# A change to a kernel

A Trainium2 kernel in Tile. Each change is traced through the code before it is run; then its result is given, and at the end why.

## The inputs

From the reference program:

~~~python
D_MODEL = 1024
BATCH = 1
SEQ = 256
DEPTH = 1
D_MIX = 512
N_BRANCH = 3
GLA_HEADS = 4
GLA_DK = 64
GLA_DV = 128
GLA_RANK = 16
GLA_TAU = 16.0
GLA_CHUNK = 64
POOL_WINDOWS = (2, 4, 8, 16)
POOL_GROUPS = 4
POOL_GC = D_MIX // POOL_GROUPS
MOBA_HEADS = 8
MOBA_DH = D_MIX // MOBA_HEADS
MOBA_BLOCK = 256
MOBA_TOPK = 3
MOBA_QBLOCK = 128
D_FF = -(-8 * D_MODEL // (3 * 256)) * 256
EPS = 1e-6
NEG = -1e30
IN_SIZES = (GLA_HEADS * GLA_DK, GLA_HEADS * GLA_DK, GLA_HEADS * GLA_DV, GLA_RANK,
            GLA_HEADS * GLA_DV, D_MIX, D_MIX, D_MIX, D_MIX, N_BRANCH * D_MODEL)
D_IN = sum(IN_SIZES)
D_FF_2 = 2816
HEAD_DIM = 64
NSA_HEADS = 8
NSA_KV_GROUPS = 2
NSA_HPG = NSA_HEADS // NSA_KV_GROUPS
CMP_BLOCK = 32
CMP_STRIDE = 16
CMP_HIDDEN = 256
SEL_BLOCK = 64
SEL_TOP_N = 16
SEL_Q_BLOCK = 64
WINDOW = 512
WIN_Q_BLOCK = 128
FOX_HEADS = 8
FOX_Q_BLOCK = 128
MEM_LEN = 256
MEM_HEADS = 4
MEM_HEAD_DIM = D_MODEL // MEM_HEADS
NUM_BUCKETS = 32
MAX_DISTANCE = 128
RMS_EPS = 1e-6
def setup_inputs(seed=0):
    out = dict(first_inputs(seed))
    for name, value in second_inputs(seed + 1).items():
        if name != "x":
            out[name + "_2"] = value
    return out
def setup_inputs(seed=0):
    import zlib
    import numpy as np
    out = dict(_drawn_inputs(seed))
    spreads = {}
    factors = {'gla_b_g': 2.933,
     'ffn1_norm_2': 8.0,
     'mix_norm_2': 8.0,
     'cmp_pos_k_2': 8.0,
     'cmp_pos_v_2': 3.42,
     'mem_q_norm_2': 8.0,
     'mem_kv_norm_2': 8.0,
     'ffn2_norm_2': 23.991,
     'final_norm_2': 8.378}
    for name, (base, spread) in spreads.items():
        noise = np.random.default_rng([zlib.crc32(name.encode()), seed]).standard_normal(out[name].shape)
        drawn = base * np.exp(spread * noise) if base else spread * noise
        out[name] = __import__('jax').numpy.asarray(drawn.astype(out[name].dtype))
    for name, factor in factors.items():
        out[name] = (out[name] * factor).astype(out[name].dtype)
    return out
~~~

## The kernel

This version passes the check below. Parts that the changes do not touch are left out, as marked.

~~~python
from contextlib import ExitStack
import numpy as np
import concourse.bacc as bacc
import concourse.bass as bass
import concourse.tile as tile
from concourse import mybir
from concourse.bass_utils import run_bass_kernel_spmd
F32 = mybir.dt.float32
F32R = mybir.dt.float32r
U32 = mybir.dt.uint32
AF = mybir.ActivationFunctionType
OP = mybir.AluOpType
AX = mybir.AxisListType
PSUM = bass.MemoryType.PSUM
T = 256
D = 1024
KD = D // 128
# ... lines 18 to 20 left out
WT = 2080
WB = 7
GLA_SLOTS = (128, 1, 2, 4, 8, 16, 32, 64, 129)
NCMP = 15
# ... lines 25 to 30 left out
def shape_constants():
# ... lines 32 to 62 left out
    cols = np.concatenate([np.arange(128), np.arange(256)])[None, :]
# ... lines 64 to 67 left out
    y = np.arange(384)
    ohr = np.zeros((33, 384), f)
    dist = 255 - y
    ohr[t5_bucket(dist), y] = dist >= 0
    ohr[32] = np.where(dist < 0, NEG, 0)
    c["oh_tok"] = ohr
    xx = np.arange(512)
    dist = xx - 256
    ohb = np.zeros((33, 512), f)
    ohb[t5_bucket(dist), xx] = dist >= 0
    ohb[32] = np.where(dist < 0, NEG, 0)
    c["oh_cmp"] = ohb
    tt = (np.arange(2)[None, :, None] * 128 + p[:, None, None])
# ... lines 81 to 86 stand in the diff
    return c
def build(nc, tc, I, out, stop=None, taps=None):
    es = ExitStack()
    with es:
        _build(nc, tc, I, out, es, stop, taps or {})
def _build(nc, tc, I, out, es, stop, taps):
    P = lambda name, bufs=1, **kw: es.enter_context(tc.tile_pool(name=name, bufs=bufs, **kw))
    wp = P("w")
    cp = P("c")
    xp = P("x")
    hp = P("h")
    sm = P("s")
    pacc = P("pacc", space=PSUM)
    psc = P("psc", space=PSUM)
    dp = P("dram", space=bass.MemoryType.DRAM)
    mm = nc.tensor.matmul
    vec, act, pool = nc.vector, nc.scalar, nc.gpsimd
# ... lines 104 to 106 left out
    def dram2(x):
        return x[0] if len(x.shape) == 3 else x
    def bcast(x, n, off=0, parts=128):
        return bass.AP(tensor=x.tensor, offset=x.offset + off, ap=[[0, parts], [1, n]])
    ident = cp.tile([128, 128], F32, name="ident")
    half = cp.tile([128, 1], F32, name="half")
    one = cp.tile([128, 1], F32, name="one")
    vec.memset(half, -0.5)
# ... lines 115 to 132 stand in the diff
            m = na * b
            H = wp.tile([128, WT // 2], F32R, name="wh", tag="wh", bufs=WB)
            L = wp.tile([128, WT // 2], F32R, name="wl", tag="wl", bufs=WB)
            r = raw[:, a0 * b:a0 * b + m]
            views = [(H[:, :m], L[:, :m], r)]
            if pairs:
                hv, lv = [w[:, :m].rearrange("p (a j g d) -> p a j g d", a=na, j=4, g=2) for w in (H, L)]
                rv = r.rearrange("p (a g j d) -> p a g j d", a=na, g=2, j=4)
                views = [(hv[:, :, :, g], lv[:, :, :, g], rv[:, :, g]) for g in range(2)]
            for hv, lv, rv in views:
                act.activation(hv, rv, AF.Copy)
                vec.tensor_tensor(lv, rv, hv.bitcast(F32), op=OP.subtract)
            parts.append((a0, na, H[:, :m].rearrange("p (a b) -> p a b", a=na),
                          L[:, :m].rearrange("p (a b) -> p a b", a=na)))
        return parts
    def wsubs(w, c0, n, K=KD, pairs=False):
        w = dram2(w)
        ks = min(K, WT // n)
        if K % ks:
            ks = K // 2
        v = w.rearrange("(k p) n -> p k n", p=128)
        return [(k0 + a0, na, H, L) for k0 in range(0, K, ks)
                for a0, na, H, L in split(v[:, k0:k0 + ks, c0:c0 + n], ks, n, pairs)]
    def mm3(ps, lh, ll, rh, rl, first, last):
        mm(ps, lh, rh, start=first, stop=False)
        mm(ps, lh, rl, start=False, stop=False)
        mm(ps, ll, rh, start=False, stop=last)
    def acc(n=512):
        return pacc.tile([128, 512], F32, name="acc", tag="acc", bufs=4)
    def tok_half(subs, n, hT, t, off=0):
        ps = acc()
        hH, hL = hT
        tot = sum(s[1] for s in subs)
        ts = slice(t * 128, t * 128 + 128)
        for k0, ks, H, L in subs:
# ... lines 168 to 172 left out
    def tok(w, c0, n, hT, evac, K=KD, subs=None):
        subs = subs or wsubs(w, c0, n, K)
        for t in range(2):
            evac(t, tok_half(subs, n, hT, t))
        return subs
    def stat(subs, sel, hT):
        ps = acc()
        hH, hL = hT
        tot = sum(s[1] for s in subs)
        for k0, ks, H, L in subs:
            for k in range(ks):
                kk = k0 + k
                mm3(ps[:, :256], sel(H[:, k]), sel(L[:, k]), hH[:, kk, :], hL[:, kk, :], kk == 0, kk == tot - 1)
        return ps[:, :256]
    def cols(j):
        return lambda w: w[:, j * 128:j * 128 + 128]
# ... lines 189 to 192 left out
        pool.tensor_tensor(r2, r, half.to_broadcast([128, m]), op=OP.pow)
        return r2
    def hl_from(ps, H, L, scale=None):
        if scale is None:
            act.activation(H, ps, AF.Copy)
            vec.tensor_tensor(L, ps, H.bitcast(F32), op=OP.subtract)
        else:
            act.activation(H, ps, AF.Copy, scale=scale)
            vec.scalar_tensor_tensor(L, ps, scale, H.bitcast(F32), op0=OP.mult, op1=OP.subtract)
    def tp_bank():
        return psc.tile([128, 512], F32, name="tp", tag="tp", bufs=2)
    def transposed(src, t, H, L, k0=0, scale=None):
        n = src.shape[-1] // 128
# ... lines 206 to 215 stand in the diff
    def small_T(ap, n):
        return (ap.tile([128, 4, T], F32R, name="oH", tag="oT", bufs=n),
                ap.tile([128, 4, T], F32R, name="oL", tag="oT", bufs=n))
    def junk(shape, name):
        return sm.tile(shape, F32, name=name, tag="junk", bufs=3)
    def wide(name):
        return hp.tile([128, 2, D], F32, name=name, tag="h8", bufs=4)
    def norm_half(src, nw, t, hT):
        sq = junk([128, D], "sq")
        ss = sm.tile([128, 1], F32, name="ss", tag="ss", bufs=4)
        act.activation(sq, src, AF.Square, accum_out=ss)
        r = rstd_of(ss, D)
        y = junk([128, D], "y")
        vec.scalar_tensor_tensor(y, src, r, nw, op0=OP.mult, op1=OP.mult)
        transposed(y, t, hT[0], hT[1])
    def norm_hT(src, nw):
        hT = hT_tiles()
        for t in range(2):
            norm_half(src[:, t], nw, t, hT)
        return hT
    def post_norm(t, ps, nw):
        ss = sm.tile([128, 2], F32, name="ss2", tag="ss2", bufs=4)
        for c in range(2):
            jk = junk([128, 512], "jk")
            act.activation(jk, ps[c], AF.Square, accum_out=ss[:, c:c + 1])
        s1 = sm.tile([128, 1], F32, name="s1", tag="ss", bufs=4)
        vec.tensor_tensor(s1, ss[:, 0:1], ss[:, 1:2], op=OP.add)
        r = rstd_of(s1, D)
        y = junk([128, D], "py")
        for c in range(2):
            cs = slice(c * 512, c * 512 + 512)
            vec.scalar_tensor_tensor(y[:, cs], ps[c], r, nw[:, cs], op0=OP.mult, op1=OP.mult)
# ... lines 248 to 258 stand in the diff
                H = fp.tile([128, nk, T], F32R, name="pH%d" % c0)
                L = fp.tile([128, nk, T], F32R, name="pL%d" % c0)
                pT.append((H, L))
                sg = wsubs(wg, c0, n)
# ... lines 263 to 281 stand in the diff
            s0 = 0
            for gsz in groups:
                subs = [(2 * s + a0, na, H, L) for s in range(s0, s0 + gsz)
                        for a0, na, H, L in split(v[:, 2 * s:2 * s + 2, :], 2, D)]
                s0 += gsz
                for t in range(2):
                    ts = slice(t * 128, t * 128 + 128)
                    for c in range(2):
                        cs = slice(c * 512, c * 512 + 512)
                        for k0, ks, H, L in subs:
                            for k in range(ks):
                                kk = k0 + k
# ... lines 294 to 299 stand in the diff
        ps = [[None, None], [None, None]]
        subs = [wsubs(w, c * 512, 512) for c in range(2)]
        for c in range(2):
            for t in range(2):
                ps[t][c] = tok_half(subs[c], 512, hT, t)
        for t in range(2):
            post(t, ps[t])
    def add_half(scale):
        def post(t, ps):
            for c in range(2):
                cs = slice(c * 512, c * 512 + 512)
                vec.scalar_tensor_tensor(x[:, t, cs], ps[c], scale, x[:, t, cs], op0=OP.mult, op1=OP.add)
        return post
    def heads_attn(ap, q, k, v, bias, n=8):
        o = [acc(), acc()]
        sums = ap.tile([128, 2, 8], F32, name="sums", tag="sums", bufs=2)
        for h in range(n):
# ... lines 317 to 322 left out
            nm = ap.tile([128, 2], F32, name="nm", tag="nm", bufs=3)
# ... lines 324 to 327 left out
            tp = tp_bank()
# ... lines 329 to 338 left out
            mm(o[1][:, hs], pT[:, 256:384], v(1, h), start=False, stop=True)
        return o, sums
    def log_sigmoid(ap, z, n, tag):
        m = junk([128, 2, n], "lsm")
        vec.scalar_tensor_tensor(m, z, -1.0, z, op0=OP.mult, op1=OP.min)
        act.activation(m, m, AF.Exp)
        act.activation(m, m, AF.Ln, bias=one)
        vec.scalar_tensor_tensor(m, z, 0.0, m, op0=OP.min, op1=OP.subtract)
        return m
    def gated(ap, m, th, y, first):
        if first:
            vec.scalar_tensor_tensor(m, th, 1.0, y, op0=OP.add, op1=OP.mult)
# ... lines 351 to 357 stand in the diff
        with tc.tile_pool(name="b1", bufs=1) as ap, ExitStack() as gs:
            gp = gs.enter_context(tc.tile_pool(name="b1g", bufs=1))
            lev_f = wp.tile([128, WT], F32, name="levf", tag="raw", bufs=3)[:, :9 * 128]
            nc.gpsimd.dma_start(lev_f, I["levels"])
# ... lines 362 to 378 stand in the diff
            ps = stat(sub, cols(0), hT)
            vec.tensor_copy(g1[0:16], ps[0:16])
            z = junk([128, 2, 256], "z")
            for t in range(2):
                ps = psc.tile([128, 512], F32, name="lg", tag="tp", bufs=2)
                mm(ps[:, :256], g1[:, t * 128:t * 128 + 128], wg2, start=True, stop=True)
                act.activation(z[:, t], ps[:, :256], AF.Copy)
            g = log_sigmoid(gp, z, 256, "g")
            gH = gp.tile([128, 2, 256], F32R, name="gH")
            gL = gp.tile([128, 2, 256], F32R, name="gL")
            hl_from(g, gH, gL)
            gq = gp.tile([128, 2, T], F32, name="gq")
            gk = gp.tile([128, 2, T], F32, name="gk")
            sub = wsubs(w_in, 0, 512)
# ... lines 393 to 399 left out
            def ev(t, ps):
                act.activation(gv[:, t], ps, AF.Copy)
            tok(w_in, 512, 512, hT, ev)
            AT = gp.tile([128, 4, 3, 128], F32, name="AT")
            for j in range(2):
                f = wide("f").rearrange("p a (s t) -> p a s t", s=8)
                for t in range(2):
                    for c in range(2):
# ... lines 408 to 411 left out
                        act.activation(f[:, t, c * 4:c * 4 + 4].rearrange("p s t -> p (s t)"), ps, AF.Exp,
                                       scale=1.0 / 16.0)
# ... lines 414 to 419 left out
                for e in range(2):
                    h = 2 * j + e
                    rs = slice(e * 64, e * 64 + 64)
                    dg = psc.tile([128, 512], F32, name="dg", tag="sc", bufs=2)
                    for t in range(2):
                        ts = slice(t * 128, t * 128 + 128)
# ... lines 426 to 430 left out
                    for t in range(2):
                        lp = psc.tile([128, 512], F32, name="lp", tag="sc", bufs=2)
                        for i in range(7):
                            m = 1 << i
                            sl = i + (1 if t == 0 else 0)
                            up = f[rs, t, sl].rearrange("p (b u m) -> p b u m", u=2, m=m)[:, :, 1, :]
                            mm(lp[:, i * 64:i * 64 + 64], kf[rs, t, sl], up, start=True, stop=True)
# ... lines 438 to 442 left out
            sr = gp.tile([128, 2, 512], F32, name="sr")
            def ev(t, ps):
                th = junk([128, 512], "th")
                act.activation(th, ps, AF.Tanh, scale=0.5)
                vec.scalar_tensor_tensor(sr[:, t], th, 1.0, ps, op0=OP.add, op1=OP.mult)
# ... lines 448 to 454 stand in the diff
                    hs = slice(h * 128, h * 128 + 128)
                    if t == 0:
                        mm(o[:, hs], AT[:, h, 0], gv[:, 0, hs], start=True, stop=True)
                    else:
                        mm(o[:, hs], AT[:, h, 2], gv[:, 0, hs], start=True, stop=False)
                        mm(o[:, hs], AT[:, h, 1], gv[:, 1, hs], start=False, stop=True)
                sq = junk([128, 4, 128], "osq")
                act.activation(sq.rearrange("p h d -> p (h d)"), o, AF.Square)
                ss = gp.tile([128, 4], F32, name="gss", tag="gss", bufs=2)
                vec.tensor_reduce(ss, sq, axis=AX.X, op=OP.add)
                r = rstd_of(ss, 128, 4)
                ya = junk([128, 512], "ya")
                for h in range(4):
                    hs = slice(h * 128, h * 128 + 128)
                    vec.scalar_tensor_tensor(ya[:, hs], o[:, hs], r[:, h:h + 1], sr[:, t, hs], op0=OP.mult,
# ... lines 470 to 477 stand in the diff
            nc.gpsimd.dma_start(band, I["band"].rearrange("p (g n) -> p g n", g=4))
            nc.gpsimd.dma_start(pw, I["pool_w"][0].rearrange("g c d -> c g d"))
            psl = bp.tile([128, 4], F32, name="psl")
            with nc.allow_non_contiguous_dma("small vector"):
                nc.gpsimd.dma_start(psl, I["pool_scale"][0].rearrange("(g p) -> p g", p=128))
            u = junk([128, 2, 512], "u")
# ... lines 484 to 490 stand in the diff
                mm(ps[:, 0:256], u[:, 0, cs], band[:, g, 0:256], start=True, stop=False)
                mm(ps[:, 128:256], u[:, 1, cs], band[:, g, 256:384], start=False, stop=True)
                pg = junk([128, 256], "pg")
                vec.tensor_copy(pg, ps[:, 0:256])
                ps2 = psc.tile([128, 512], F32, name="pl2", tag="tp", bufs=2)
                mm(ps2[:, 0:256], pw[:, g], pg, start=True, stop=True)
                hl_from(ps2[:, 0:256], ob[0][:, g], ob[1][:, g], psl[:, g:g + 1])
            mq = bp.tile([128, 4, T], F32, name="mq")
            mk = bp.tile([128, 4, T], F32, name="mk")
            sub = wsubs(w_in, 2064, 512)
            for j in range(4):
                ps = stat(sub, cols(j), hT)
                act.activation(mq[:, j], ps, AF.Copy, scale=0.125)
            sub = wsubs(w_in, 2576, 512)
            for j in range(4):
                ps = stat(sub, cols(j), hT)
                vec.tensor_copy(mk[:, j], ps)
            mv = bp.tile([128, 2, 512], F32, name="mv")
            def ev(t, ps):
                act.activation(mv[:, t], ps, AF.Copy)
            tok(w_in, 3088, 512, hT, ev)
            def bias(h, s, sc):
                vec.scalar_tensor_tensor(s, dist, -(2.0 ** -(h + 1)), sc[:, :384], op0=OP.mult, op1=OP.add)
            rs = lambda h: slice((h % 2) * 64, (h % 2) * 64 + 64)
            o, sums = heads_attn(bp, lambda h: mq[rs(h), h // 2], lambda h: mk[rs(h), h // 2],
# ... lines 516 to 522 stand in the diff
                                  rc[:, t, :, None].to_broadcast([128, 8, 64]), op=OP.mult)
# ... lines 524 to 552 stand in the diff
            nc.gpsimd.dma_start(tb[0:32], I["rel_bias_table_2"])
            oht = junk([33, 384], "oht")
            nc.gpsimd.dma_start(oht, I["oh_tok"])
            ohc = junk([33, 512], "ohc")
            nc.gpsimd.dma_start(ohc, I["oh_cmp"])
            dr = dp.tile([8, 128, 384], F32, name="dr")
            db = dp.tile([8, 512], F32, name="db")
            for oh, n in ((oht, 384), (ohc, 512)):
                ps = tp_bank()
                mm(ps[0:8, :n], tb, oh, start=True, stop=True)
                rr = junk([8, 512], "rr")
                vec.tensor_copy(rr[:, :n], ps[0:8, :n])
                if n == 384:
# ... lines 566 to 572 stand in the diff
            for h in range(8):
                nc.gpsimd.dma_start(bT[h * 15:h * 15 + 15],
                                    bass.AP(tensor=db.tensor, offset=db.offset + h * 512 + 1,
                                            ap=[[16, NCMP], [1, 256]]))
# ... lines 577 to 579 left out
            for t in range(2):
                ps = tp_bank()
                mm(ps[:, 0:120], bT[:, t * 128:t * 128 + 128], flip, start=True, stop=True)
                vec.tensor_copy(bcm[:, t], ps[:, 0:120])
            cmask = bp.tile([128, 2, NCMP], F32, name="cmask")
            nc.gpsimd.dma_start(cmask, I["cmp_mask"].rearrange("p (t c) -> p t c", t=2))
            chead = bp.tile([120, 8], F32, name="chead")
            nc.gpsimd.dma_start(chead, I["cmp_head"])
            crep = bp.tile([NCMP, 120], F32, name="crep")
# ... lines 589 to 595 stand in the diff
                ps = stat(sub, cols(j), hT)
                pv = ps.rearrange("p (t r) -> p r t", r=2)
                vec.tensor_copy(kv2[0:64, 0], pv[0:64, 0])
                act.activation(tmp[0:64, 1], pv[0:64, 1], AF.Copy)
                act.activation(tmp[64:128, 0], pv[64:128, 0], AF.Copy)
                vec.tensor_copy(kv2[64:128, 1], pv[64:128, 1])
                nc.gpsimd.dma_start(kv2[64:128, 0], tmp[0:64, 1])
                nc.gpsimd.dma_start(kv2[0:64, 1], tmp[64:128, 0])
# ... lines 604 to 615 stand in the diff
            sub = wsubs(w, 0, 512, pairs=True)
            for j in range(4):
                ps = stat(sub, cols(j), hT)
                act.activation(qn[:, j], ps, AF.Copy, scale=0.125)
            sub = wsubs(w, 896, 408)
            kw_ = bp.tile([128, T], F32, name="kw_")
            vec.tensor_copy(kw_, stat(sub, cols(1), hT))
            vsw = bp.tile([128, 2, 384], F32, name="vsw")
            gth = bp.tile([128, 2, 24], F32, name="gth")
            def ev(t, ps):
                act.activation(vsw[:, t], ps[:, 0:384], AF.Copy)
                act.activation(gth[:, t], ps[:, 384:408], AF.Tanh, scale=0.5)
# ... lines 628 to 649 stand in the diff
                vec.tensor_tensor(h3, hx, hx, op=OP.mult)
                vec.tensor_scalar(h3, h3, 0.044715, 1.0, op0=OP.mult, op1=OP.add)
                vec.tensor_tensor(h3, h3, hx, op=OP.mult)
                act.activation(h3, h3, AF.Tanh, scale=float(np.sqrt(2.0 / np.pi)))
                vec.tensor_scalar(hx, hx, 0.5, None, op0=OP.mult)
                vec.scalar_tensor_tensor(hid.rearrange("p m g c -> p m (g c)"), h3, 1.0, hx, op0=OP.add, op1=OP.mult)
                ps = tp_bank()
                for g in range(2):
                    for m in range(2):
                        if nm == "k":
                            mm(ps[g * 64:g * 64 + 64, 0:NCMP], w2[:, m], hid[:, m, g], start=m == 0, stop=m == 1)
# ... lines 661 to 675 left out
            on = bp.tile([128, 2, 512], F32, name="on")
            h8 = lambda a: a.rearrange("p (h d) -> p h d", h=8)
            def combine(i, t, o, sums, first):
# ... lines 679 to 686 left out
                else:
                    tmp = junk([128, 512], "ctmp")
                    vec.tensor_tensor(h8(tmp), h8(o), fb, op=OP.mult)
                    pool.tensor_tensor(on[:, t], on[:, t], tmp, op=OP.add)
            for t in range(2):
                ts = slice(t * 128, t * 128 + 128)
# ... lines 693 to 709 left out
                tp = tp_bank()
# ... lines 711 to 714 left out
                mm(o, pcT, vbd.rearrange("p g j d -> p (g j d)"), start=True, stop=True)
                combine(0, t, o, sums, True)
                tap("cmp%d" % t, on[:, t])
            def bias(h, s, sc):
                vec.tensor_tensor(s[:, 0:128], sc[:, 0:128], Tz[:, h, 128:256], op=OP.add)
                vec.tensor_tensor(s[:, 128:384], sc[:, 128:384], Tz[:, h], op=OP.add)
            for i, (kk, v0) in enumerate(((ks_, 0), (kw_, 256))):
                o, sums = heads_attn(bp, lambda h: qn[grow(h), h % 4], lambda h: kk[grow(h)],
                                     lambda s, h: vsw[:, s, v0 + (h // 4) * 64:v0 + (h // 4) * 64 + 64], bias)
                for t in range(2):
                    combine(1 + i, t, o[t], sums[:, t], False)
            oa = small_T(ap, 4)
# ... lines 727 to 732 stand in the diff
            nc.gpsimd.dma_start(tri, I["tri"])
            causal = bp.tile([128, 128], F32, name="causal")
            nc.gpsimd.dma_start(causal, I["causal"])
            bfg = bp.tile([128, 8], F32, name="bfg")
            nc.gpsimd.dma_start(bfg, bcast(I["mix_b_forget_2"], 8))
            qf = bp.tile([128, 4, T], F32, name="qf")
            kf = bp.tile([128, 4, T], F32, name="kf2")
            vf = bp.tile([128, 2, 512], F32, name="vf")
            fz = bp.tile([128, 2, 8], F32, name="fz")
            sub = wsubs(w, 2328 + 260, 260)
            def ev(t, ps):
                act.activation(vf[:, t, 260:512], ps[:, 0:252], AF.Copy)
                vec.tensor_tensor(fz[:, t], ps[:, 252:260], bfg, op=OP.add)
# ... lines 746 to 766 left out
            def ev(t, ps):
                act.activation(vf[:, t, 0:260], ps[:, 0:260], AF.Copy)
            tok(w, 2328, 260, hT, ev)
            sub = wsubs(w, 1304, 512)
            for j in range(4):
                act.activation(qf[:, j], stat(sub, cols(j), hT), AF.Copy, scale=0.125)
            sub = wsubs(w, 1816, 512)
            for j in range(4):
                vec.tensor_copy(kf[:, j], stat(sub, cols(j), hT))
            def bias(h, s, sc):
                vec.scalar_tensor_tensor(s[:, 0:128], sc[:, 0:128], ct[:, 0, h:h + 1], fb[:, h, 0:128], op0=OP.add,
                                         op1=OP.add)
                vec.scalar_tensor_tensor(s[:, 128:384], sc[:, 128:384], ct[:, 1, h:h + 1], fb[:, h, 128:384],
                                         op0=OP.add, op1=OP.add)
            rs = lambda h: slice((h % 2) * 64, (h % 2) * 64 + 64)
            o, sums = heads_attn(bp, lambda h: qf[rs(h), h // 2], lambda h: kf[rs(h), h // 2],
                                 lambda s, h: vf[:, s, h * 64:h * 64 + 64], bias)
            rc = bp.tile([128, 2, 8], F32, name="rc2")
            vec.reciprocal(rc, sums)
            ob = small_T(ap, 4)
            for t in range(2):
                ym = junk([128, 512], "ym")
# ... lines 789 to 802 stand in the diff
                    def ev(t, ps):
                        gated(bp, mixed[:, t, c * 512:c * 512 + 512], ths[b, c][:, t], ps, b == 0)
                    tok(I[wn], c * 512, 512, oT, ev, K=4)
            mT = hT_tiles()
# ... lines 807 to 827 stand in the diff
                sub = wsubs(I["mem_w_q_2"], c * 512, 512)
                for j in range(4):
                    act.activation(qT[:, c * 4 + j], stat(sub, cols(j), hT), AF.Copy, scale=1.0 / 16.0)
            oT = hT_tiles()
            for h in range(4):
                sc = psc.tile([128, 512], F32, name="msc", tag="sc", bufs=2)
                sums = ap.tile([128, 2], F32, name="msum", tag="msum", bufs=2)
                nm = ap.tile([128, 2], F32, name="mnm", tag="mnm", bufs=2)
                p = ap.tile([128, 2, 256], F32, name="mp", tag="mp", bufs=2)
                for t in range(2):
                    ts = slice(t * 128, t * 128 + 128)
# ... lines 839 to 847 left out
                tp = tp_bank()
# ... lines 849 to 862 left out
    def final():
        nw = norm_w(I["final_norm_2"])
        for t in range(2):
            sq = junk([128, D], "sq")
            ss = sm.tile([128, 1], F32, name="ss", tag="ss", bufs=4)
            act.activation(sq, x[:, t], AF.Square, accum_out=ss)
            r = rstd_of(ss, D)
            y = junk([128, D], "y")
            vec.scalar_tensor_tensor(y, x[:, t], r, nw, op0=OP.mult, op1=OP.mult)
            nc.sync.dma_start(out[0, t * 128:t * 128 + 128], y)
    def dump():
        nc.sync.dma_start(out[0].rearrange("(h p) d -> p h d", p=128), x)
    block1_mixer()
    if stop == "mix1":
# ... lines 877 to 886 stand in the diff
    if stop == "mix2":
        return dump()
# ... lines 889 to 895 stand in the diff
    "w_branch_b", "w_branch_c", "w_out", "norm_mix_post", "norm_ffn_pre", "ffn_w_gate", "ffn_w_up", "ffn_w_down",
    "norm_ffn_post", "mem_2", "rel_bias_table_2", "ffn1_norm_2", "ffn1_w_gate_2", "ffn1_w_up_2", "ffn1_w_down_2",
    "mix_norm_2", "mix_w_in_2", "mix_b_forget_2", "cmp_pos_k_2", "cmp_pos_v_2", "cmp_k_w1_2", "cmp_k_w2_2",
    "cmp_v_w1_2", "cmp_v_w2_2", "w_up_nsa_2", "w_up_fox_2", "mix_w_out_2", "mem_q_norm_2", "mem_kv_norm_2",
    "mem_w_q_2", "mem_w_kv_2", "mem_w_o_2", "ffn2_norm_2", "ffn2_w_gate_2", "ffn2_w_up_2", "ffn2_w_down_2",
    "final_norm_2",
]
def kernel(**inputs):
    nc = bacc.Bacc("TRN2", target_bir_lowering=False, num_devices=1)
    arrays = {n: np.ascontiguousarray(inputs[n]) for n in _INS}
    arrays.update(shape_constants())
    I = {n: nc.dram_tensor("in_" + n, a.shape, mybir.dt.from_np(a.dtype), kind="ExternalInput").ap()
# ... lines 908 to 913 left out
~~~

## The check

Each version is built for the chip and then run in the instruction-level simulator with its race detector on. The run must end, and the outputs must be finite and agree with the reference within bounds. A version can fail by a data race, a semaphore race, a deadlock, NaN or inf, wrong values, a read of memory that it has not written, or a refusal by the build. The simulator fills memory that was never written with NaN and refuses most reads of bytes that still belong to an earlier tile. Tile gives a tile its slot at its first write; tiles of one tag take their slots in the order in which the code first writes them, while other ready work may be reordered; a deadlock over slots is found when the kernel is built. The race detector takes semaphore waits and drains, with what follows from them, as order. Queue order serves between TensorE's matmuls and transposes, except in the row-tile case below; on another engine it does not order a compute instruction's write after an earlier compute instruction's read, whatever the distance. It also counts as data races, when nothing orders them, two engines on one PSUM bank and 32-partition quadrant, reads included; two matmuls from different row tiles of one tiling mode into one bank and quadrant; and two Pool instructions in which different Q7 cores both read or both write the same 16 partitions, the cores being counted from each operand's start partition. A wait on an engine's compute instruction covers its earlier compute instructions. Most reads of SBUF or PSUM bytes last written under another tensor's name are refused, padding included.

## Change 1, to the kernel above

~~~diff
--- before.py
+++ after.py
@@ -81,6 +81,8 @@
     c["cmp_mask"] = (tt >= np.arange(NCMP)[None, None, :] * 16 + 31).astype(f).reshape(128, 2 * NCMP)
     hc = np.arange(8 * NCMP)
     c["cmp_head"] = (hc[:, None] // NCMP == np.arange(8)[None, :]).astype(f)
+    blk = np.arange(128)
+    c["cmp_sum"] = ((blk[:, None] % 32 == np.arange(32)[None, :]) & (blk[:, None] % 32 < 30)).astype(f)
     c["cmp_flip"] = ((hc[:, None] // NCMP == hc[None, :] // NCMP)
                      & (hc[:, None] % NCMP == NCMP - 1 - hc[None, :] % NCMP)).astype(f)
     c["cmp_rep"] = (np.arange(NCMP)[:, None] == hc[None, :] % NCMP).astype(f)
@@ -115,18 +117,24 @@
     vec.memset(one, 1.0)
     x = xp.tile([128, 2, D], F32, name="x")
     xin = I["x"][0].rearrange("(h p) d -> p h d", p=128)
-    nc.scalar.dma_start(x[:, 0], xin[:, 0])
-    nc.gpsimd.dma_start(x[:, 1], xin[:, 1])
-    def norm_w(src):
+    for t in range(2):
+        nc.sync.dma_start(x[:, t], xin[:, t])
+    def norm_w(src, eng=nc.gpsimd):
         t = sm.tile([128, D], F32, name="nw", tag="nw", bufs=2)
-        nc.gpsimd.dma_start(t, bcast(src, D))
+        eng.dma_start(t, bcast(src, D))
         return t
-    nw0 = norm_w(I["norm_mix_pre"])
-    nc.gpsimd.dma_start(ident, I["ident"])
+    nw0 = norm_w(I["norm_mix_pre"], nc.scalar)
+    nc.scalar.dma_start(ident, I["ident"])
     def split(src, a, b, pairs=False):
         n = a * b
         raw = wp.tile([128, WT], F32, name="raw", tag="raw", bufs=3)
-        nc.sync.dma_start(raw[:, :n].rearrange("p (a b) -> p a b", a=a), src)
+        rv = raw[:, :n].rearrange("p (a b) -> p a b", a=a)
+        if isinstance(src, list):
+            w = b // len(src)
+            for i, one_src in enumerate(src):
+                nc.sync.dma_start(rv[:, :, i * w:i * w + w], one_src)
+        else:
+            nc.sync.dma_start(rv, src)
         parts = []
         na = a if n <= WT // 2 else a // 2
         for a0 in range(0, a, na):
@@ -206,10 +214,12 @@
         for g in range(0, n, 4):
             tp = tp_bank()
             for k in range(4):
-                nc.tensor.transpose(tp[:, k * 128:k * 128 + 128], src[:, (g + k) * 128:(g + k + 1) * 128], ident)
+                last = nc.tensor.transpose(tp[:, k * 128:k * 128 + 128], src[:, (g + k) * 128:(g + k + 1) * 128],
+                                           ident)
             ts = slice(t * 128, t * 128 + 128)
             hl_from(tp.rearrange("p (k t) -> p k t", k=4), H[:, k0 + g:k0 + g + 4, ts], L[:, k0 + g:k0 + g + 4, ts],
                     scale)
+        return last
     def hT_tiles(k=KD):
         return (hp.tile([128, k, T], F32R, name="hH", tag="h8", bufs=4),
                 hp.tile([128, k, T], F32R, name="hL", tag="h8", bufs=4))
@@ -248,11 +258,17 @@
         for c in range(2):
             cs = slice(c * 512, c * 512 + 512)
             vec.tensor_tensor(x[:, t, cs], x[:, t, cs], y[:, cs], op=OP.add)
-    def ffn(src, nw, wg, wu, wd, post, then):
+    def ffn(src, nw, wg, wu, wd, post, fill=None):
         hT = norm_hT(src, nw)
         KF = FF // 128
         with tc.tile_pool(name="ffn", bufs=1) as fp:
+            if fill:
+                fill(fp)
             pT = []
+            late = []
+            def flush():
+                while late:
+                    late.pop(0)()
             for c0 in range(0, FF, 512):
                 n = min(512, FF - c0)
                 nk = n // 128
@@ -263,19 +279,22 @@
                 gs = []
                 for t in range(2):
                     ps = tok_half(sg, n, hT, t)
+                    flush()
                     g = fp.tile([128, 512], F32, name="g", tag="g", bufs=4)
                     act.activation(g[:, :n], ps[:, :n], AF.Silu)
                     gs.append(g)
                 su = wsubs(wu, c0, n)
                 for t in range(2):
                     ps = tok_half(su, n, hT, t)
-                    g = gs[t]
-                    vec.tensor_tensor(g[:, :n], g[:, :n], ps[:, :n], op=OP.mult)
-                    tp = tp_bank()
-                    for k in range(nk):
-                        nc.tensor.transpose(tp[:, k * 128:k * 128 + 128], g[:, k * 128:k * 128 + 128], ident)
-                    ts = slice(t * 128, t * 128 + 128)
-                    hl_from(tp[:, :n].rearrange("p (k t) -> p k t", k=nk), H[:, :, ts], L[:, :, ts])
+                    flush()
+                    vec.tensor_tensor(gs[t][:, :n], gs[t][:, :n], ps[:, :n], op=OP.mult)
+                    def tail(g=gs[t], t=t, n=n, nk=nk, H=H, L=L):
+                        tp = tp_bank()
+                        for k in range(nk):
+                            nc.tensor.transpose(tp[:, k * 128:k * 128 + 128], g[:, k * 128:k * 128 + 128], ident)
+                        ts = slice(t * 128, t * 128 + 128)
+                        hl_from(tp[:, :n].rearrange("p (k t) -> p k t", k=nk), H[:, :, ts], L[:, :, ts])
+                    late.append(tail)
             v = dram2(wd).rearrange("(k p) n -> p k n", p=128)
             accs = [[acc(), acc()] for t in range(2)]
             groups = [1] * 7 + [2, 2]
@@ -294,6 +313,7 @@
                                 pH, pL = pT[kk // 4]
                                 mm3(accs[t][c], pH[:, kk % 4, ts], pL[:, kk % 4, ts], H[:, k, cs], L[:, k, cs],
                                     kk == 0, kk == KF - 1)
+                    flush()
             for t in range(2):
                 post(t, accs[t])
     def out_proj(w, hT, post):
@@ -351,7 +371,7 @@
         else:
             tmp = junk([128, 512], "gtmp")
             vec.scalar_tensor_tensor(tmp, th, 1.0, y, op0=OP.add, op1=OP.mult)
-            pool.tensor_tensor(m, m, tmp, op=OP.add)
+            return pool.tensor_tensor(m, m, tmp, op=OP.add)
     def block1_mixer():
         hT = norm_hT(x, nw0)
         w_in = I["w_in"]
@@ -362,17 +382,15 @@
             lev = gp.tile([128, 9 * 128], F32R, name="lev")
             lmask = gp.tile([128, 7, 64], F32, name="lmask")
             nc.gpsimd.dma_start(lmask, I["level_mask"].rearrange("p (l n) -> p l n", l=7))
-            wg2 = ap.tile([33, 256], F32, name="wg2")
+            wg2 = gp.tile([33, 256], F32, name="wg2")
             vec.memset(wg2, 0.0)
             nc.gpsimd.dma_start(wg2[0:16], I["gla_w_g2"][0])
             nc.gpsimd.dma_start(wg2[32:33], I["gla_b_g"])
-            g1 = ap.tile([33, T], F32, name="g1")
+            g1 = gp.tile([33, T], F32, name="g1")
             vec.memset(g1, 0.0)
             vec.memset(g1[32:33], 1.0)
-            gnw = ap.tile([128, 128], F32, name="gnw")
+            gnw = gp.tile([128, 128], F32, name="gnw")
             nc.gpsimd.dma_start(gnw, bcast(I["gla_norm"], 128))
-            dist = ap.tile([128, 384], F32, name="dist")
-            nc.gpsimd.dma_start(dist, I["dist"])
             act.activation(lev, lev_f, AF.Copy)
             pool.tensor_scalar(gnw, gnw, 0.5, None, op0=OP.mult)
             sub = wsubs(w_in, 1024, 128)
@@ -448,7 +466,7 @@
                 srv = sr[:, t].rearrange("p (h d) -> p h d", h=4)
                 pool.tensor_tensor(srv, srv, gnw[:, None, :].to_broadcast([128, 4, 128]), op=OP.mult)
             tok(w_in, 1040, 512, hT, ev)
-            oa = small_T(ap, 6)
+            oa = small_T(ap, 2)
             for t in range(2):
                 o = acc()
                 for h in range(4):
@@ -470,8 +488,19 @@
                                              op1=OP.mult)
                 transposed(ya, t, oa[0], oa[1])
                 tap("gla%d" % t, ya)
+            ths = {}
+            def gates(bs, c):
+                for b in bs:
+                    th = ap.tile([128, 2, 512], F32, name="gth%d%d" % (b, c), tag="gth", bufs=4)
+                    ths[b, c] = th
+                    def ev(t, ps):
+                        act.activation(th[:, t], ps, AF.Tanh, scale=0.5)
+                    tok(w_in, 3600 + b * D + c * 512, 512, hT, ev)
+            gates([1, 0, 2], 0)
             gs.close()
             bp = gs.enter_context(tc.tile_pool(name="b1m", bufs=1))
+            dist = bp.tile([128, 384], F32, name="dist")
+            nc.gpsimd.dma_start(dist, I["dist"])
             braw = wp.tile([128, WT], F32, name="band", tag="raw", bufs=3)
             band = braw[:, :1536].rearrange("p (g n) -> p g n", g=4)
             pw = braw[:, 1536:2048].rearrange("p (g n) -> p g n", g=4)
@@ -484,7 +513,7 @@
             def ev(t, ps):
                 act.activation(u[:, t], ps, AF.Copy)
             tok(w_in, 1552, 512, hT, ev)
-            ob = small_T(ap, 6)
+            ob = small_T(bp, 4)
             for g in range(4):
                 cs = slice(g * 128, g * 128 + 128)
                 ps = psc.tile([128, 512], F32, name="pl", tag="tp", bufs=2)
@@ -516,7 +545,7 @@
                                  lambda s, h: mv[:, s, h * 64:h * 64 + 64], bias)
             rc = bp.tile([128, 2, 8], F32, name="rc")
             vec.reciprocal(rc, sums)
-            oc = small_T(ap, 6)
+            oc = small_T(bp, 4)
             for t in range(2):
                 ym = junk([128, 512], "ym")
                 vec.tensor_tensor(ym.rearrange("p (h d) -> p h d", h=8), o[t].rearrange("p (h d) -> p h d", h=8),
@@ -524,29 +553,36 @@
                 transposed(ym, t, oc[0], oc[1])
                 tap("moba%d" % t, ym)
             mixed = wide("mixed")
-            for c in range(2):
-                ths = {}
-                for b in range(3):
-                    th = bp.tile([128, 2, 512], F32, name="gth%d%d" % (b, c), tag="gth", bufs=4)
-                    ths[b] = th
-                    def ev(t, ps):
-                        act.activation(th[:, t], ps, AF.Tanh, scale=0.5)
-                    tok(w_in, 3600 + b * D + c * 512, 512, hT, ev)
-                for b, (wn, oT) in enumerate((("w_branch_b", ob), ("w_branch_a", oa), ("w_branch_c", oc))):
-                    gi = (1, 0, 2)[b]
-                    def ev(t, ps):
-                        gated(bp, mixed[:, t, c * 512:c * 512 + 512], ths[gi][:, t], ps, b == 0)
-                    tok(I[wn], c * 512, 512, oT, ev, K=4)
+            last_add = []
+            def branch(b, c):
+                wn, oT = (("w_branch_a", oa), ("w_branch_b", ob), ("w_branch_c", oc))[b]
+                th = ths[b, c]
+                def ev(t, ps):
+                    last_add.append(gated(bp, mixed[:, t, c * 512:c * 512 + 512], th[:, t], ps, b == 1))
+                tok(I[wn], c * 512, 512, oT, ev, K=4)
+            gates([1], 1)
+            branch(1, 0)
+            gates([0], 1)
+            branch(0, 0)
+            gates([2], 1)
+            branch(1, 1)
+            branch(0, 1)
+            branch(2, 0)
+            branch(2, 1)
             mT = hT_tiles()
             for t in range(2):
-                transposed(mixed[:, t], t, mT[0], mT[1], scale=0.5)
+                last = transposed(mixed[:, t], t, mT[0], mT[1], scale=0.5)
                 tap("mixed%d" % t, mixed[:, t])
+            with tc.issue_after(last.ins), tc.issue_after(last_add[-1].ins):
+                mem_norm()
             nw = norm_w(I["norm_mix_post"])
             out_proj(I["w_out"], mT, lambda t, ps: post_norm(t, ps, nw))
     def block2_mixer():
         hT = norm_hT(x, norm_w(I["mix_norm_2"]))
         w = I["mix_w_in_2"]
         with tc.tile_pool(name="b2", bufs=1) as ap, ExitStack() as gs:
+            with tc.tile_pool(name="b2v", bufs=1) as vp:
+                mem_v(vp)
             bp = gs.enter_context(tc.tile_pool(name="b2n", bufs=1))
             tb = bp.tile([33, 8], F32, name="tb")
             vec.memset(tb, 1.0)
@@ -566,7 +602,7 @@
                     nc.gpsimd.dma_start(dr, rr[:, None, :n].to_broadcast([8, 128, n]))
                 else:
                     nc.gpsimd.dma_start(db, rr)
-            Tz = bp.tile([128, 8, 256], F32, name="Tz")
+            Tz = wide("Tz").rearrange("p a (b n) -> p (a b) n", n=256)
             nc.gpsimd.dma_start(Tz, bass.AP(tensor=dr.tensor, offset=dr.offset + 127,
                                             ap=[[383, 128], [128 * 384, 8], [1, 256]]))
             bT = junk([120, 256], "bT")
@@ -589,7 +625,11 @@
             nc.gpsimd.dma_start(crep, I["cmp_rep"])
             kvs = {}
             sub = wsubs(w, 512, 384)
-            xq = {}
+            sel = bp.tile([128, 32], F32, name="sel")
+            nc.gpsimd.dma_start(sel, I["cmp_sum"])
+            X = hp.tile([128, 16, 128], F32R, name="X", tag="h8", bufs=4)
+            act.activation(X.rearrange("p i (a n) -> p i a n", n=32)[:, :, :, 30:32],
+                           sel[:, 0:1, None, None].to_broadcast([128, 16, 4, 2]), AF.Copy, scale=0.0)
             for j, nm in enumerate(("k", "v")):
                 kv2 = bp.tile([128, 2, 128], F32, name="kv2" + nm)
                 tmp = junk([128, 2, 128], "kvt" + nm)
@@ -604,12 +644,15 @@
                 pos = bp.tile([128, 16], F32, name="pos" + nm)
                 with nc.allow_non_contiguous_dma("small table"):
                     nc.gpsimd.dma_start(pos, I["cmp_pos_%s_2" % nm][0].rearrange("(i r) d -> (r d) i", r=2))
-                xk = bp.tile([128, 16, 2, NCMP], F32, name="xk" + nm)
+                xk = bp.tile([128, 16, 2, NCMP], F32, name="xk", tag="xk", bufs=1)
                 for g in range(2):
                     src = bass.AP(tensor=kv2.tensor, offset=kv2[:, g].offset,
                                   ap=[list(kv2.ap[0]), [1, 16], [8, NCMP]])
                     vec.tensor_tensor(xk[:, :, g], src, pos[:, :, None].to_broadcast([128, 16, NCMP]), op=OP.add)
-                xq[nm] = xk
+                e0 = 64 if nm == "v" else 0
+                xkf = xk.rearrange("p i g c -> p i (g c)")
+                act.activation(X[:, :, e0:e0 + 30], xkf, AF.Copy)
+                vec.tensor_tensor(X[:, :, e0 + 32:e0 + 62], xkf, X[:, :, e0:e0 + 30].bitcast(F32), op=OP.subtract)
             ks_ = bp.tile([128, T], F32, name="ks_")
             vec.tensor_copy(ks_, stat(sub, cols(2), hT))
             qn = bp.tile([128, 4, T], F32, name="qn")
@@ -628,22 +671,25 @@
             tok(w, 896, 408, hT, ev, subs=sub)
             kc = bp.tile([128, NCMP], F32, name="kc")
             vc = bp.tile([NCMP, 128], F32, name="vc")
-            for nm in ("k", "v"):
+            w1 = [dram2(I["cmp_%s_w1_2" % nm]).rearrange("(i p) n -> p i n", p=128) for nm in ("k", "v")]
+            hps = acc()
+            for i0 in range(0, 16, 4):
+                for k0, ks, H, L in split([w[:, i0:i0 + 4] for w in w1], 4, 512):
+                    for k in range(ks):
+                        i = i0 + k0 + k
+                        mm(hps, X[:, i], H[:, k], start=i == 0, stop=False)
+                        mm(hps, X[:, i], L[:, k], start=False, stop=i == 15)
+            hsb = junk([128, 512], "hsb")
+            act.activation(hsb, hps, AF.Copy)
+            for n, nm in enumerate(("k", "v")):
                 hid = bp.tile([128, 2, 2, NCMP], F32, name="hid", tag="hid", bufs=2)
-                w1 = dram2(I["cmp_%s_w1_2" % nm]).rearrange("(i p) n -> p i n", p=128)
-                raws = []
-                for i0 in (0, 8):
-                    raw = wp.tile([128, WT], F32, name="raw1", tag="raw", bufs=3)
-                    rv = raw[:, :2048].rearrange("p (a b) -> p a b", a=8)
-                    nc.sync.dma_start(rv, w1[:, i0:i0 + 8])
-                    raws.append(rv)
                 w2 = bp.tile([128, 2, 64], F32, name="w2", tag="w2", bufs=2)
                 nc.gpsimd.dma_start(w2, dram2(I["cmp_%s_w2_2" % nm]).rearrange("(k p) n -> p k n", p=128))
                 ps = tp_bank()
+                rs = slice(n * 64, n * 64 + 64)
                 for m in range(2):
-                    for i in range(16):
-                        mm(ps[:, m * 32:m * 32 + 30], raws[i // 8][:, i % 8, m * 128:m * 128 + 128],
-                           xq[nm][:, i].rearrange("p g c -> p (g c)"), start=i == 0, stop=i == 15)
+                    c0 = n * 256 + m * 128
+                    mm(ps[:, m * 32:m * 32 + 32], hsb[rs, c0:c0 + 128], sel[rs], start=True, stop=True)
                 hx = bp.tile([128, 2, 30], F32, name="hx", tag="hx", bufs=2)
                 vec.tensor_copy(hx, ps[:, 0:64].rearrange("p (m n) -> p m n", m=2)[:, :, 0:30])
                 h3 = bp.tile([128, 2, 30], F32, name="h3", tag="hx3", bufs=2)
@@ -727,6 +773,14 @@
             for t in range(2):
                 transposed(on[:, t], t, oa[0], oa[1])
                 tap("nsa%d" % t, on[:, t])
+            ths = {}
+            for b in range(2):
+                for c in range(2):
+                    th = ap.tile([128, 2, 512], F32, name="g2th%d%d" % (b, c), tag="gth", bufs=4)
+                    ths[b, c] = th
+                    def ev(t, ps):
+                        act.activation(th[:, t], ps, AF.Tanh, scale=0.5)
+                    tok(w, 2848 + b * D + c * 512, 512, hT, ev)
             gs.close()
             bp = gs.enter_context(tc.tile_pool(name="b2f", bufs=1))
             tri = bp.tile([128, 256], F32, name="tri")
@@ -789,14 +843,6 @@
                 vec.tensor_tensor(h8(ym), h8(o[t]), rc[:, t, :, None].to_broadcast([128, 8, 64]), op=OP.mult)
                 transposed(ym, t, ob[0], ob[1])
                 tap("fox%d" % t, ym)
-            ths = {}
-            for b in range(2):
-                for c in range(2):
-                    th = bp.tile([128, 2, 512], F32, name="g2th%d%d" % (b, c), tag="gth", bufs=4)
-                    ths[b, c] = th
-                    def ev(t, ps):
-                        act.activation(th[:, t], ps, AF.Tanh, scale=0.5)
-                    tok(w, 2848 + b * D + c * 512, 512, hT, ev)
             mixed = wide("mixed")
             for b, (wn, oT) in enumerate((("w_up_nsa_2", oa), ("w_up_fox_2", ob))):
                 for c in range(2):
@@ -807,21 +853,37 @@
             for t in range(2):
                 transposed(mixed[:, t], t, mT[0], mT[1], scale=0.5)
             out_proj(I["mix_w_out_2"], mT, add_half(1.0))
+    mkv = dp.tile([128, 2, 8, T], F32, name="mkv")
+    mnT = []
+    def mem_norm():
+        nw = norm_w(I["mem_kv_norm_2"])
+        mnT.extend(hT_tiles())
+        for t in range(2):
+            mt = junk([128, D], "memx")
+            nc.gpsimd.dma_start(mt, I["mem_2"][0, t * 128:t * 128 + 128])
+            norm_half(mt, nw, t, mnT)
+    def mem_k(c):
+        def fill(fp):
+            for u in range(2):
+                sub = wsubs(I["mem_w_kv_2"], c * 512 + u * 256, 256)
+                for j in range(2):
+                    sp = fp.tile([128, T], F32, name="sp", tag="sp", bufs=2)
+                    act.activation(sp, stat(sub, cols(j), mnT), AF.Copy)
+                    nc.gpsimd.dma_start(mkv[:, 0, c * 4 + u * 2 + j], sp)
+        return fill
+    def mem_v(fp):
+        for u in range(4):
+            def ev(t, ps):
+                sp = fp.tile([128, T], F32, name="sp", tag="sp", bufs=2)
+                act.activation(sp, ps[:, :T], AF.Copy)
+                nc.gpsimd.dma_start(mkv[:, 1, t * 4 + u], sp)
+            tok(I["mem_w_kv_2"], D + u * 256, 256, mnT, ev)
     def mem_attn():
         with tc.tile_pool(name="mem", bufs=1) as ap:
-            mt = ap.tile([128, 2, D], F32, name="memx")
-            nc.gpsimd.dma_start(mt, I["mem_2"][0].rearrange("(h p) d -> p h d", p=128))
-            mnT = norm_hT(mt, norm_w(I["mem_kv_norm_2"]))
-            kT = ap.tile([128, 8, T], F32, name="mkT")
-            for c in range(2):
-                sub = wsubs(I["mem_w_kv_2"], c * 512, 512)
-                for j in range(4):
-                    act.activation(kT[:, c * 4 + j], stat(sub, cols(j), mnT), AF.Copy)
-            v = ap.tile([128, 2, D], F32, name="mv2")
-            for c in range(2):
-                def ev(t, ps):
-                    act.activation(v[:, t, c * 512:c * 512 + 512], ps, AF.Copy)
-                tok(I["mem_w_kv_2"], D + c * 512, 512, mnT, ev)
+            kv = ap.tile([128, 2, 8, T], F32, name="mkvs")
+            nc.gpsimd.dma_start(kv, mkv)
+            kT = kv[:, 0]
+            v = kv[:, 1].rearrange("p (t k) d -> p t (k d)", t=2)
             hT = norm_hT(x, norm_w(I["mem_q_norm_2"]))
             qT = ap.tile([128, 8, T], F32, name="mqT")
             for c in range(2):
@@ -877,10 +939,10 @@
         return dump()
     nwp = norm_w(I["norm_ffn_post"])
     ffn(x, norm_w(I["norm_ffn_pre"]), I["ffn_w_gate"], I["ffn_w_up"], I["ffn_w_down"],
-        lambda t, ps: post_norm(t, ps, nwp), None)
+        lambda t, ps: post_norm(t, ps, nwp), mem_k(0))
     if stop == "ffn":
         return dump()
-    ffn(x, norm_w(I["ffn1_norm_2"]), I["ffn1_w_gate_2"], I["ffn1_w_up_2"], I["ffn1_w_down_2"], add_half(0.5), None)
+    ffn(x, norm_w(I["ffn1_norm_2"]), I["ffn1_w_gate_2"], I["ffn1_w_up_2"], I["ffn1_w_down_2"], add_half(0.5), mem_k(1))
     if stop == "ffn1":
         return dump()
     block2_mixer()
@@ -889,7 +951,7 @@
     mem_attn()
     if stop == "mem":
         return dump()
-    ffn(x, norm_w(I["ffn2_norm_2"]), I["ffn2_w_gate_2"], I["ffn2_w_up_2"], I["ffn2_w_down_2"], add_half(0.5), None)
+    ffn(x, norm_w(I["ffn2_norm_2"]), I["ffn2_w_gate_2"], I["ffn2_w_up_2"], I["ffn2_w_down_2"], add_half(0.5))
     final()
 _INS = [
     "x", "norm_mix_pre", "w_in", "gla_w_g2", "gla_b_g", "gla_norm", "pool_w", "pool_scale", "w_branch_a",
~~~

### Trace

1. Hunks in order.
 - `cmp_sum`: new [128,32] constant.
 - x, `nw0` and `ident` loads move to the sync and scalar queues.
 - `split` accepts a list of sources (tag raw).
 - `transposed` returns its last transpose.
 - `ffn`: `fill(fp)`, deferred `tail` closures with `flush()` (tags g, tp, acc).
 - `gated` returns the Pool add.
 - block 1: `wg2`, `g1`, `gnw` go to gp and `dist` to b1m; `oa` has 2 slots; `ob`, `oc` sit in bp with 4; `gth` moves to ap; branches are reordered; `mem_norm` runs under `issue_after`.
 - block 2: `mem_v`; `Tz` and `X` in tag h8; one `xk` slot; joined k/v first layer through `hps`, `hsb`, `sel`; gates earlier, in ap.
 - `mkv` in DRAM replaces on-chip memory k/v; `mem_attn` reads it back.

2. `cmp_sum`. Entry (p, j) is 1 when p%32 == j and j < 30. Row 5 and row 37 both select column 5; rows 30, 31, 62, 63 are zero. `arrays.update(shape_constants())` makes it an input, so `I["cmp_sum"]` exists.

3. Loads. `nc.scalar.dma_start(ident, ...)` casts nothing, so HWDGE is legal. Both x halves are written before `norm_hT(x, nw0)`, and Tile generates the waits.

4. `split` with a list: a=4, b=512, n=2048 ≤ 2080. The part width w is 256 and the destinations are columns 0:256 and 256:512, each [128,4,256]. Then na=2 and m=1024 ≤ 1040. Does the new name `rv` harm later code? It is only rebound in the views after the DMA; `w` in the comprehensions is local. Closed.

5. `ffn` deferral. In c0=0, t=0: `late` is empty and g0 is written; t=1 gives g1. For su t=0 the product goes in g0 and a tail is queued. At su t=1 the flush runs g0's tail, then g1's is queued. At c0=512, sg t=0, the flush runs g1's tail before a third g is written. At most 4 g slots are live. The default arguments bind g, t, n, nk, H, L. Last trip: n=256, nk=2; its t=1 tail is left after the loop. `flush()` stands in the t loop after the c loop, so it runs after group 0, t=0. That group reads kk=0,1, from pT[0]; pT[5] is first read at kk=20. Written in time. The four accs use acc banks while the tail uses a tp bank. No cycle.

6. `fill`. `mem_k(c)`: u=0,1 and j=0,1 write chunk c*4+u*2+j from columns c*512+u*256+j*128. For c=1, u=1, j=1 this is chunk 7, column 896. `wsubs` with n=256 takes ks=8, and split uses na=4. `sp` has two 1 KiB slots, each freed by its DMA. Space in ffn: wp 83200, hp 32768, x 8192, nw 8192, junk 12288, ident 512 give 145152; pH/pL 45056, g 8192, sp 2048 give 200448, plus small tiles, below about 212,800.

7. h8 slots (4, each 8192 B). Block 1 end: hT 2 and mixed 1. mT takes the fourth and one hT slot, since the last hT reader, `gates([2], 1)`, stands earlier. `mnT` takes the other hT slot and mixed's slot after its transposes. The next ffn's hT takes mT's after out_proj. Through both ffns: hT 2, mnT 2. In block 2: hT 2, mnT 2, and `mem_v` is mnT's last reader. Then `Tz` and `X` take those two. Block 2's mixed takes Tz's or X's slot, and mT takes hT's after the Fox projections. Never five are needed. Closed.

8. Gates in block 1, tag gth with 4 slots: (1,0), (0,0), (2,0), then (1,1) fills. `branch(1, 0)` frees one for (0,1); `branch(0, 0)` frees one for (2,1). Last: (1,1), (0,1), (2,0), (2,1) are read. Does an add precede its initial write? `b == 1` writes column half 0 in branch(1,0) and half 1 in branch(1,1), both before the adds there. Weight, gate and operand pairing stays a/0/oa, b/1/ob, c/2/oc. `dist` is written in b1m before `bias` reads it; `gnw`, `g1`, `wg2` have their last printed readers before `gs.close()`.

9. `issue_after`. `last` is the second half's last TensorE transpose; `last_add[-1]` comes from branch(2,1), t=1, the adding path, so it is not None. The edges point from later-traced instructions to earlier ones. Could a slot loop form? mem_norm's junk order is memx, sq, y per half, three slots, and none of the awaited instructions needs a slot mem_norm holds. `nw` has two slots: nw0 is done, mem's takes one, norm_mix_post's the other. `nwp` then takes one freed by mem_norm. No loop. `mem_norm`, `mkv` and `mnT` are bound before `block1_mixer()` is called.

10. `Tz`: [128,2,1024] viewed with n=256 gives b=4, so [128,8,256], the same index as before.

11. `X` coverage. The view with n=32 gives a=4, so the pads are 30:32, 62:64, 94:96, 126:128. k fills 0:30 and 32:62; v fills 64:94 and 96:126. All 128 columns are written. The source `sel` is finite and scale 0.0 gives zero. Input and output have three free dimensions. One `xk` slot: k's X writes finish with it before v's write, by the slot wait.

12. First layer. `mm(hps, X[:, i], H[:, k])` is F32R by F32R, K=128, M=128, N=512, exactly one bank. Indices i run 0 to 15, start at 0, stop on L at 15. Hi and lo rows times H and L give all four products. Rows 0:64 by columns 0:256 are k; rows 64:128 by 256:512 are v. Crossed quarters are finite and, in `hsb`, unread. Then `hsb[rs, c0:c0+128]` with `sel[rs]` has K=64, output [128,32]: the sum of hi and lo rows. For n=1, m=1, c0=384 and rs=64:128. Both operands start at partition 64.

13. Row tiles: n=0 uses rows 0:64 and n=1 rows 64:128. Do they meet in one bank? Each n takes its own `tp_bank()`; the only reuse comes after the earlier tile's reader, `vec.tensor_copy(hx, ...)` or a later evacuation, which Tile waits for. Both m matmuls of one n share a row tile. Columns m*32:m*32+32 are disjoint and nothing accumulates across them. Closed.

14. `mkv`. mem_v writes chunk t*4+u; the view `p (t k) d -> p t (k d)` reads t's columns at u*256. All 16 chunks are written: 8 by mem_k(0) and mem_k(1), 8 by mem_v. The reload runs on gpsimd; same queue gives no order by the Trainium skill's DMA page, so the completion waits carry it. `mkv` is a pool tile, so Tile records those dependencies.

15. Space in b2n: ap grows by gth 16384, bp loses Tz 8192 and one xk 1920 and gains sel 128. Net +6400. The total cannot be formed, as `heads_attn` and compressed-attention tiles are left out. A bound: the old Fox phase held ap oT 16384, gth 16384, and about 26.3 KB of printed tiles if `fb` is [128,8,384], so its unseen tiles were at most near 8 KB. The printed b2n tiles make about 25 KB; with 8 KB this comes near 33 KB, against about 34 KB free. Tight, yet not shown to overflow. b1m: ap 24576 + oT 16384 + dist 1536 is less than the old 45056. `mem_attn` shrinks.

16. Gates in block 2 now precede `gs.close()`; they live in ap and survive it. Their reads `ths[b, c]` come in the mixing loop.

17. Weighing. No race, unwritten byte, slot cycle or wrong index was found. The riskiest new access is the `X` stationary operand with its pad columns, closed by the four-fold 30:32 write. The remaining doubt is the b2n space total and the unseen lines. The forecast is that the version passes.

Verdict before the run: it passes the check (chance of passing: 82 in 100).

### Result

The version passed the check.

## Why change 1 passed

A near version deadlocked:

~~~text
DeadlockException: Deadlock detected!
Tile gth11_1646 (needed by I-1692, InstActivation from kernel.py::497) is waiting for a slot of tag 'gth' of pool 'b1' (bufs=4); all of that tag's slots are held by gth00_804, gth01_1573, gth10_731, gth20_877.
Tile acc_1802 (needed by I-1803, InstMatmult from kernel.py::165) is waiting for a slot of tag 'acc' (without tag= or offset=, a tile's tag is its name) of pool 'pacc' (bufs=4); all of that tag's slots are held by acc_1667, acc_1693, acc_1740, acc_1766.
[cut]
~~~

From that version to this one:

~~~diff
--- before.py
+++ after.py
@@ -555,11 +555,19 @@
             mixed = wide("mixed")
             last_add = []
-            gates([0, 1, 2], 1)
-            for c in range(2):
-                for b, wn, oT in ((1, "w_branch_b", ob), (0, "w_branch_a", oa), (2, "w_branch_c", oc)):
-                    th = ths[b, c]
-                    def ev(t, ps):
-                        last_add.append(gated(bp, mixed[:, t, c * 512:c * 512 + 512], th[:, t], ps, b == 1))
-                    tok(I[wn], c * 512, 512, oT, ev, K=4)
+            def branch(b, c):
+                wn, oT = (("w_branch_a", oa), ("w_branch_b", ob), ("w_branch_c", oc))[b]
+                th = ths[b, c]
+                def ev(t, ps):
+                    last_add.append(gated(bp, mixed[:, t, c * 512:c * 512 + 512], th[:, t], ps, b == 1))
+                tok(I[wn], c * 512, 512, oT, ev, K=4)
+            gates([1], 1)
+            branch(1, 0)
+            gates([0], 1)
+            branch(0, 0)
+            gates([2], 1)
+            branch(1, 1)
+            branch(0, 1)
+            branch(2, 0)
+            branch(2, 1)
             mT = hT_tiles()
             for t in range(2):
~~~

The easiest place to break is tag `gth` of pool `b1`, with `bufs=4`. `gates([1, 0, 2], 0)` fills three slots before the MoBA work, so one is left. The near version then ran `gates([0, 1, 2], 1)` before any branch read. Its message shows gth01 in the last slot and gth11 waiting, while gth00, gth10 and gth20 wait for branch reads that stand later in the code. The jam reaches `acc`: acc_1802 waits on four held `acc` tiles. Likely these hold gate projections that cannot be drained into their `gth` tiles.

The passing version needs one new slot at a time. `gates([1], 1)` takes the fourth. `branch(1, 0)` is the last reader of `ths[1, 0]`, so `gates([0], 1)` has a slot. `branch(0, 0)` releases `ths[0, 0]` for `gates([2], 1)`. The last four branches need no new gate tile. Each half of `mixed` is still initialised by b == 1 before the Pool adds.

The rule is from the check's statement: tiles of one tag get slots in the code's order of first write. The message confirms it.

The other new risks close too. `X` has its pad columns written, and the last ffn `tail` is flushed before `pT[5]` is read at kk=20.

On a chip. No chip run of this version is shown, and a pass in the simulator leaves that open.

The trace in hindsight. The forecast was right. Step 8 decided it: it walked the four gate slots through the branches in the right order, though it did not follow the held `acc` banks.

Step 7: "mT takes hT's" is not shown. When block 2's `mT` is written, `mixed` holds one of the four slots and the other three are free, and nothing printed says which two `mT` takes. The count, never five, holds either way.

Step 15: "about 25 KB" is false. The b2n tiles with printed shapes make about 21,600 bytes, near 22,500 with `bcm`. Its bound, "at most near 8 KB", comes from the Fox phase and cannot cover tiles used only in compressed attention. Those lines are left out, so that part was a guess.

The result settles that b2n fits and that the `issue_after` edges build.

To carry over. When tiles that outlive a phase are hoisted into a tag with fixed slots, walk the first writes and last reads in code order, and check that each new tile's slot is released by a reader standing before it.
